# A change to a kernel

A Trainium2 kernel in raw Bass. Each change is traced through the code before it is run; then its result is given, and at the end why.

## The inputs

From the reference program:

~~~python
D_MODEL = 1024
BATCH = 1
SEQ = 2048
DEPTH = 1
DEC_BATCH = 1
DEC_SEQ = 64
PAST_LEN = 4096
CHUNK = 64
D_MIX = D_MODEL
ATTN_HEADS = 8
ATTN_KV_HEADS = 2
HEAD_DIM = 64
ATTN_GROUP = ATTN_HEADS // ATTN_KV_HEADS
ATTN_DIM = ATTN_HEADS * HEAD_DIM
KV_DIM = ATTN_KV_HEADS * HEAD_DIM
WINDOW = 128
GLA_HEADS = 4
GLA_DK = 32
GLA_DV = 64
GLA_KDIM = GLA_HEADS * GLA_DK
GLA_VDIM = GLA_HEADS * GLA_DV
GLA_LOWRANK = 16
GLA_TAU = 16.0
CONV_DIM = D_MIX - ATTN_DIM - GLA_VDIM
CONV_WIDTH = 31
NORM_EPS = 1e-6
NEG_INF = -1e30
IN_SPLITS = (ATTN_DIM, KV_DIM, KV_DIM, ATTN_DIM,
             GLA_KDIM, GLA_KDIM, GLA_VDIM, GLA_VDIM, GLA_LOWRANK,
             CONV_DIM, CONV_DIM, CONV_DIM)
IN_COLS = 2832
kernel_name = 'hybrid_streaming_encoder_step'
_drawn_inputs = setup_inputs
def setup_inputs(seed: int = 0) -> dict:
    key = jax.random.key(seed)
    ks = jax.random.split(key, 24)
    f32 = jnp.float32
    nrm = lambda k, shape, scale: jax.random.normal(k, shape, f32) * scale
    win_rows = min(WINDOW, PAST_LEN)
    return {
        'x_prompt': nrm(ks[0], (BATCH, SEQ, D_MODEL), 1.0),
        'x_sample': nrm(ks[1], (DEC_BATCH, DEC_SEQ, D_MODEL), 1.0),
        'cache_k': nrm(ks[2], (DEPTH, DEC_BATCH, win_rows, ATTN_KV_HEADS, HEAD_DIM), 1.0),
        'cache_v': nrm(ks[3], (DEPTH, DEC_BATCH, win_rows, ATTN_KV_HEADS, HEAD_DIM), 0.5),
        'state_gla': nrm(ks[4], (DEPTH, DEC_BATCH, GLA_HEADS, GLA_DK, GLA_DV), 0.5),
        'state_conv': nrm(ks[5], (DEPTH, DEC_BATCH, CONV_WIDTH - 1, CONV_DIM), 0.5),
        'norm_gain': 1.0 + nrm(ks[6], (DEPTH, D_MODEL), 0.05),
        'w_in': nrm(ks[7], (DEPTH, D_MODEL, IN_COLS), D_MODEL ** -0.5),
        'q_norm_gain': 1.0 + nrm(ks[8], (DEPTH, HEAD_DIM), 0.05),
        'k_norm_gain': 1.0 + nrm(ks[9], (DEPTH, HEAD_DIM), 0.05),
        'attn_sinks': nrm(ks[10], (DEPTH, ATTN_HEADS), 0.5),
        'gla_w_gate_up': nrm(ks[11], (DEPTH, GLA_LOWRANK, GLA_KDIM), GLA_LOWRANK ** -0.5),
        'gla_b_gate': nrm(ks[12], (DEPTH, GLA_KDIM), 0.1),
        'gla_norm_gain': 1.0 + nrm(ks[13], (DEPTH, GLA_DV), 0.05),
        'conv_w': nrm(ks[14], (DEPTH, CONV_WIDTH, CONV_DIM), CONV_WIDTH ** -0.5),
        'conv_b': nrm(ks[15], (DEPTH, CONV_DIM), 0.02),
        'conv_ln_gain': 1.0 + nrm(ks[16], (DEPTH, CONV_DIM), 0.05),
        'conv_ln_bias': nrm(ks[17], (DEPTH, CONV_DIM), 0.02),
        'conv_w_pw': nrm(ks[18], (DEPTH, CONV_DIM, CONV_DIM), CONV_DIM ** -0.5),
        'conv_b_pw': nrm(ks[19], (DEPTH, CONV_DIM), 0.02),
        'w_out': nrm(ks[20], (DEPTH, D_MIX, D_MODEL), D_MIX ** -0.5),
    }
def setup_inputs(seed=0):
    import zlib
    import numpy as np
    out = dict(_drawn_inputs(seed))
    spreads = {}
    factors = {'q_norm_gain': 23.857,
     'attn_sinks': 57.84,
     'gla_norm_gain': 3.987,
     'conv_b': 8.0,
     'conv_ln_gain': 5.26,
     'conv_ln_bias': 28.061,
     'conv_b_pw': 8.0}
    for name, (base, spread) in spreads.items():
        noise = np.random.default_rng([zlib.crc32(name.encode()), seed]).standard_normal(out[name].shape)
        drawn = base * np.exp(spread * noise) if base else spread * noise
        out[name] = __import__('jax').numpy.asarray(drawn.astype(out[name].dtype))
    for name, factor in factors.items():
        out[name] = (out[name] * factor).astype(out[name].dtype)
    return out
~~~

## The kernel

This version passes the check below. Parts that the changes do not touch are left out, as marked.

~~~python
from contextlib import ExitStack
import numpy as np
import concourse.bass as bass
from concourse import mybir
ALU = mybir.AluOpType
ACT = mybir.ActivationFunctionType
AX = mybir.AxisListType
F32 = mybir.dt.float32
F32R = mybir.dt.float32r
BF16 = mybir.dt.bfloat16
U16 = mybir.dt.uint16
U32 = mybir.dt.uint32
P = 128
D = 1024
KT = D // P
SEQ = 2048
DEC = 64
CHUNK = 64
TILES = SEQ // P + 1
LAST = TILES - 1
HEADS, KVH, HD = 8, 2, 64
GROUP = HEADS // KVH
GH, GK, GV, LR = 4, 32, 64, 16
CW = 31
HIST = CW - 1
CD = 256
CJ = CD // P
# ... lines 28 to 34 left out
CHUNKS_B = [[CGL, CV], [GLR, GVC], [GGC, CG], [GQK]]
WIDTH_A = [sum(w for _, w in c) for c in CHUNKS_A]
# ... lines 37 to 42 stand in the diff
STAGE_AT = (0, 512, 1280, 1792)
P_DVE, P_ACT = (0, 1, 2, 4, 6), (3, 5, 7)
# ... lines 45 to 47 left out
OUTS = [(1, SEQ, D), (1, DEC, D), (1, 1, P, KVH, HD), (1, 1, P, KVH, HD), (1, 1, GH, GK, GV), (P, CJ, HIST),
# ... lines 49 to 66 left out
def need(eng, sem, count):
    if isinstance(count, int) and count <= 0:
        return
    eng.wait_ge(sem, count)
def width(b):
    return WIDE if b == 0 else 256
def groups(b):
    if b < 0 or b >= NB:
        return []
    return [(0, 0, 256, (0, 1)), (1, 256, DEC, (2,))] if b == 0 else [(b + 1, 0, 256, (0, 1))]
def groups_before(b):
    return 0 if b <= 0 else b + 1
def tiles(b):
    return [i for _, _, _, own in groups(b) for i in own]
def tile_no(b, i):
    return i if b == 0 else 2 * b + 1 + i
# ... lines 83 to 91 left out
SLOT = slots()
# ... lines 93 to 102 left out
ORDER = banks()
BANK = {s: n % 3 for n, s in enumerate(ORDER)}
# ... lines 105 to 115 left out
W_OUT = KT * sum(WIDTH_B[:3])
W_COLS = W_OUT + 4 * D
def build(nc, ins, consts, x_T, outs):
# ... lines 119 to 124 left out
    def sb(name, shape, dt=F32, ctx=es):
        return ctx.enter_context(nc.sbuf_tensor(name, shape, dt))
    def sem(name):
        return es.enter_context(nc.semaphore(name))
    with es:
        whi = sb("whi", [P, W_COLS], F32R)
        wlo = sb("wlo", [P, W_COLS], F32R)
        ident = sb("ident", [P, P])
# ... lines 133 to 137 left out
        res = [sb(f"res{i}", [P, D]) for i in range(2)]
# ... lines 139 to 180 left out
        ckcat = sb("ckcat", [P, KVH, 2, P], F32R, ea)
        ea.close()
# ... lines 183 to 188 stand in the diff
        ub = [sb("ub0", [P, CJ, UB])]
        gvt = sb("gvt", [P, 3, 256])
# ... lines 191 to 194 left out
        ybg, ybc = [[sb(f"yb{s}{i}", [P, CJ, WIDE], F32R) for i in ("h", "l")] for s in ("g", "c")]
# ... lines 196 to 199 left out
        acc = sb("acc", [P, CJ, U1 - U0 + DEC])
# ... lines 201 to 216 left out
        on = sb("on", [P, 3, 256])
# ... lines 218 to 221 left out
        mv = sb("mv", [P, 3, 2])
        mve = sb("mve", [P, 3])
        rs = sb("rs", [P, 3])
        cn = on
        cl = sb("cl", [P, CJ, WIDE])
# ... lines 227 to 238 left out
        T = [es.enter_context(nc.psum_tensor(f"T{i}", [P, 512], F32)) for i in range(3)]
        J = [es.enter_context(nc.psum_tensor(f"J{i}", [P, 512], F32)) for i in range(3)]
        S = [es.enter_context(nc.psum_tensor(f"S{i}", [P, 512], F32)) for i in range(2)]
        f = lambda t: t.bitcast(F32)
        def weights(col, width):
            if isinstance(col, tuple):
                return w2hi[:, col[0]:col[0] + width], w2lo[:, col[0]:col[0] + width]
            return whi[:, col:col + width], wlo[:, col:col + width]
# ... lines 247 to 264 left out
        A, B = Pass("a", CHUNKS_A, (0, 1, 2)), Pass("b", CHUNKS_B, (0, 1, 2, 3))
# ... lines 266 to 285 left out
        c_hi, c_lo, c_psum, c_taken = sem("cache_hi"), sem("cache_lo"), sem("cache_psum"), sem("cache_taken")
        slot_done = sem("projection_or_output_done")
        k_taken = sem("gla_k_taken")
        xb_loaded, params_ready = sem("x_pair_loaded"), sem("params_ready")
        states_stored, u_stored, u_copied = sem("states_stored"), sem("u_stored"), sem("u_copied")
        gv_taken, lr_psum, lr_T = sem("v_taken"), sem("lowrank_psum"), sem("lowrank_T")
        z_psum, z_parts, z_exp, z_ln, la_ready = (sem("gate_logit_psum"), sem("gate_logit_parts"),
                                                 sem("gate_logit_exp"), sem("gate_logit_ln"), sem("log_decay_ready"))
# ... lines 294 to 296 left out
        kT_psum, ke_taken, a_psum, a_masked = (sem("gla_kT_psum"), sem("gla_k_end_taken"), sem("gla_scores_psum"),
                                               sem("gla_scores_masked"))
        su_psum, go_psum, g_state = sem("gla_state_psum"), sem("gla_o_psum"), sem("gla_state_ready")
        go_sq, go_ss, go_ms, go_r, go_n = (sem("gla_o_squared"), sem("gla_o_sums"), sem("gla_o_mean"),
                                           sem("gla_o_rinv"), sem("gla_o_normed"))
        oT_psum, yg_ready, yg_hi, yg_lo = sem("gla_oT_psum"), sem("gla_y_ready"), sem("gla_y_hi"), sem("gla_y_lo")
# ... lines 303 to 305 left out
        cT_psum, bn_step, ln_mean, ln_r, cn_ready = (sem("cT_psum"), sem("ln_step"), sem("ln_mean"), sem("ln_rinv"),
                                                    sem("conv_normed"))
        cnT_psum, cl_ready, cth_ready, cs_ready = (sem("cnT_psum"), sem("ln_affine_ready"), sem("conv_tanh"),
                                                  sem("conv_silu"))
        pw_psum, yc_ready, yc_hi, yc_lo = sem("pw_psum"), sem("conv_y_ready"), sem("conv_y_hi"), sem("conv_y_lo")
# ... lines 311 to 317 left out
        def load_weights(eng, ps, first, last):
            for n, (part, k, what, col, width) in list(enumerate(ps.pieces))[first:last]:
# ... lines 320 to 323 left out
                dst = stage(stage_of(ps, n))
                if part == "in":
                    at = 0
# ... lines 327 to 364 left out
        def x_rows(src_p, src_s, t, cols=slice(0, D)):
# ... lines 366 to 374 left out
        def load_x(t):
            need(nc.sync, x_stored[t.par], 16 * t.half)
            src, rows = (xT_s[:, :, :], DEC) if t.n == LAST else (xT_p[t.n], P)
# ... lines 378 to 381 left out
        def load_pair(b):
# ... lines 383 to 388 left out
            for i in tiles(b):
                n, w = (TILES - 1, DEC) if i == 2 else (2 * b + i, P)
                nc.sync.dma_start(xbraw[:, :, i * P:i * P + w], xs[n, :, :, 0:w]).then_inc(xb_loaded, 16)
        def pair_cols(b, i):
            return slice(i * P, i * P + (DEC if i == 2 else P))
        def split_pair_hi(b, i):
            nc.scalar.wait_ge(xb_loaded, 16 * (tile_no(b, 0) + len(tiles(b))))
            cols = pair_cols(b, i)
            nc.scalar.activation(xbh[:, :, cols], xbraw[:, :, cols], ACT.Copy).then_inc(xb_hi, 1)
        def split_pair_lo(b, i):
            nc.vector.wait_ge(xb_hi, tile_no(b, i) + 1)
            cols = pair_cols(b, i)
            nc.vector.tensor_tensor(xbl[:, :, cols], xbraw[:, :, cols], f(xbh[:, :, cols]), ALU.subtract).then_inc(
                xb_lo, 1)
        def out_rows(b, i, cols=slice(0, D)):
            if i == 2:
                return slice(DEC, P), ys[0, 0:DEC, cols]
            return slice(0, P), yp[0, (2 * b + i) * P:(2 * b + i + 1) * P, cols]
        def load_res_b(b, i):
            n = tile_no(b, i)
# ... lines 409 to 421 stand in the diff
                nc.sync.wait_ge(ps.wlo, 3 * KT)
            if ps is A:
                src, rows = x_rows(io["x_prompt"], io["x_sample"], t)
            else:
                src, rows = x_rows(yp, ys, t)
            nc.sync.dma_start(res[t.par][0:rows, :], src).then_inc(ps.res_loaded[t.par], 16)
        def store_out(ps, t):
            for h in range(2):
                need(nc.sync, ps.out_added, 2 * t.n + h + 1)
                dst, rows = x_rows(yp, ys, t, slice(h * 512, (h + 1) * 512))
                nc.sync.dma_start(dst, res[t.par][0:rows, h * 512:(h + 1) * 512]).then_inc(
# ... lines 433 to 471 left out
        def project(ps, t, c, bank, half=None):
# ... lines 473 to 479 left out
            ks = range(KT) if half is None else range(half * KT // 2, (half + 1) * KT // 2)
            for k in ks:
                hi, lo = weights((k * width,) if c == 3 else base + k * width, width)
# ... lines 483 to 489 left out
        def output(ps, t, h, bank):
            if h == 0:
                nc.tensor.wait_ge(ps.y_lo, (t.n + 1) * (2 if ps is A else 1))
            if t.fixed and t.n == 0:
                nc.tensor.wait_ge(ps.wlo, len(ps.pieces))
            for k in range(4):
                col = W_OUT + k * D + h * 512
                hi, lo = weights(col, 512)
# ... lines 498 to 501 left out
        def add_out(ps, t, h, bank):
            if h == 0:
                nc.vector.wait_ge(ps.res_loaded[t.par], 16 * (t.half + 1))
            nc.vector.wait_ge(ps.out_psum, 2 * t.n + h + 1)
            dst = res[t.par][:, h * 512:(h + 1) * 512]
            nc.vector.tensor_tensor(dst, bank[:, :], dst, ALU.add).then_inc(ps.out_added, 1)
# ... lines 508 to 513 stand in the diff
            return buf[:, 0:CJ * w].rearrange("p (j n) -> p j n", n=w)
        def over_tiles(eng, body):
# ... lines 516 to 522 stand in the diff
            return {"cgl": (th_ready, 2 * b + j + 1), "cv": (u_ready, 2 * b + j + 1),
                    "gv": (gv_taken, 2 * (tile_no(b, j) + 1)), "gg": (gate_raw, 4 * b + j + 1),
                    "cg": (gate_raw, 4 * b + j + 3), "gk": (k_taken, b + 1), "gq": (q_ready, b + 1),
# ... lines 526 to 532 stand in the diff
        def when(t, *steps):
            for s in steps if t.real() else ():
# ... lines 535 to 538 left out
        def _(sp):
            sp.dma_start(gain[:, :], io["norm_gain"][0].rearrange("(k p) -> p k", p=P)).then_inc(first_consts, 16)
# ... lines 541 to 545 left out
            sp.dma_start(ident[:, :], ident_d).then_inc(ident_loaded, 16)
# ... lines 547 to 557 left out
            def body_a(t):
# ... lines 559 to 578 left out
                if t.fixed and t.n + 1 in (LAST - 1, LAST):
                    rows = P if t.n + 1 == LAST - 1 else DEC
                    k_dst, v_dst = (pk_o, pv_o) if rows == P else (sk_o, sv_o)
                    sp.wait_ge(n_step, 5 * (t.n + 2))
# ... lines 583 to 592 left out
            over_tiles(sp, body_a)
            load_weights(sp, B, 3 * KT, 4 * KT)
            for b in range(NB + 1):
                p = b - 1
                if b == NB:
                    sp.wait_ge(u_copied, 2)
                    sp.dma_start(pc_o, ust[:, 0, :, :]).then_inc(u_stored, 16)
# ... lines 600 to 606 stand in the diff
                if b == 0:
                    sp.wait_ge(u_copied, 1)
# ... lines 609 to 614 stand in the diff
                for i in tiles(p):
                    if i == 2:
                        load_res_b(p, i)
                    store_out_b(p, i)
                if b in (0, NB - 1):
                    st, dst, n = (sts, ss_o, 2) if b == 0 else (stp, ps_o, TILES - 1)
                    sp.wait_ge(g_state, n + 1)
                    for h in range(GH):
                        sp.dma_start(dst[0, 0, h], st[h * GK:(h + 1) * GK, h * GV:(h + 1) * GV]).then_inc(
                            states_stored, 16)
            for i in range(2):
                sp.wait_ge(B.out_stored[i], 32 * ((TILES + 1 - i) // 2))
            sp.wait_ge(states_stored, 16 * 8)
            sp.wait_ge(u_stored, 16 * 2)
        @block.gpsimd
        def _(pool):
# ... lines 631 to 654 left out
            def o_rinv(g):
                gi, _, w, own = g
                a, e = own[0] * GH, own[-1] * GH + GH
                rows = slice(0, min(w, P))
                pool.wait_ge(go_ss, gi + 1)
                need(pool, go_n, gi)
                nc.gpsimd.tensor_tensor(oms[rows, a:e], oss[rows, a:e], eps_h[rows, a:e], ALU.add).then_inc(go_ms, 1)
                pool.wait_ge(go_ms, gi + 1)
                nc.gpsimd.tensor_tensor(orr[rows, a:e], oms[rows, a:e], mhalf[rows, a:e], ALU.pow).then_inc(go_r, 1)
            def ln_rinv(g):
                gi, _, w, own = g
                a, e = own[0], own[-1] + 1
                rows = slice(0, min(w, P))
                pool.wait_ge(bn_step, 2 * gi + 2)
                nc.gpsimd.tensor_tensor(mve[rows, a:e], mv[rows, a:e, 1], eps_3[rows, a:e], ALU.add).then_inc(ln_mean, 1)
                pool.wait_ge(ln_mean, gi + 1)
                need(pool, cn_ready, gi)
                nc.gpsimd.tensor_tensor(rs[rows, a:e], mve[rows, a:e], mhalf[rows, a:e], ALU.pow).then_inc(ln_r, 1)
            def gate(b, n):
                w, at = width(b), 4 * b + n
                dst = (ggate if n < 2 else cgate[b % 2])[:, n % 2, 0:w]
                pool.wait_ge(gate_raw, at + 1)
                nc.gpsimd.tensor_tensor(dst, dst, graw[n % 2][:, 0:w], ALU.mult).then_inc(gate_mul, 1)
                pool.wait_ge(gate_mul, at + 1)
# ... lines 679 to 691 stand in the diff
            def glu_tanh(b, j):
                n = SLOT["cgl", b, j]
                act.wait_ge(slot_done, n + 1)
                need(act, u_ready, 2 * b + j)
                nc.scalar.activation(th[:, 0:width(b)], bank_of("cgl", b, j)[:, 0:width(b)], ACT.Tanh, scale=0.5).then_inc(
                    th_ready, 1)
            def body_a(t):
# ... lines 699 to 722 left out
                if t.real():
                    def qk_taken(n):
                        act.wait_ge(qkT_psum, 3 * t.n + n + 1)
                        src = (T[2], T[1], T[0])[n][:, :].rearrange("p (a b) -> p a b", b=P)
# ... lines 727 to 827 left out
            def o_square(g):
                gi, _, w, own = g
                rows = slice(0, min(w, P))
                bank = T[0] if own == (2,) else S[1]
                act.wait_ge(go_psum, go_count(g))
                need(act, cnT_psum, groups_before(max(gi - 1, 0)))
                nc.scalar.activation(on[rows, own[0]:own[-1] + 1, :], bank[rows, 0:256 * len(own)].rearrange(
                    "p (i n) -> p i n", n=256), ACT.Square).then_inc(go_sq, 1)
# ... lines 836 to 875 left out
            def take_kend(b):
# ... lines 877 to 881 left out
                last.then_inc(ke_taken, 1)
            def q_blocks(b):
                act.wait_ge(q_ready, b + 1)
                need(act, a_psum, tile_no(b, 0))
# ... lines 886 to 889 left out
            def conv_silu(g):
# ... lines 891 to 897 stand in the diff
                    nc.scalar.activation(cl[:, j, off:off + w], bank[:, j * 256:j * 256 + w], ACT.Identity,
                                         scale=convp[:, 1, j:j + 1], bias=convp[:, 2, j:j + 1]).then_inc(cl_ready, 1)
                act.wait_ge(cl_ready, 2 * gi + 2)
                nc.scalar.activation(cth[:, :, off:off + w], cl[:, :, off:off + w], ACT.Tanh, scale=0.5).then_inc(
                    cth_ready, 1)
            def y_hi(g, src, dst, scale, ready, done):
                gi, off, w, own = g
                act.wait_ge(ready, gi + 1)
                b = max(gi - 1, 0)
                if b == 0:
                    act.wait_ge(B.wlo, 4 * KT if dst is ybg else len(B.pieces))
                    act.wait_ge(A.out_psum, 2 * TILES)
                else:
                    act.wait_ge(slot_done, SLOT["out", b - 1, 2 * tiles(b - 1)[-1] + 1] + 1)
# ... lines 912 to 918 stand in the diff
                    glu_tanh(b, 0)
                    glu_tanh(b, 1)
                if b == 1:
                    act.wait_ge(A.out_psum, 2 * TILES)
                    split_hi(B, OUT_HI, OUT_HI + 2)
                for g in done:
                    y_hi(g, on_y(g), ybg, 4.0, yg_ready, yg_hi)
                for i in tiles(b):
# ... lines 927 to 929 left out
                if b == 0:
                    act.wait_ge(A.y_lo, 2 * TILES)
# ... lines 932 to 954 left out
                for g in done:
                    y_hi(g, cl[:, :, g[1]:g[1] + g[2]], ybc, 0.25, yc_ready, yc_hi)
                if cur:
                    take_kend(b)
# ... lines 959 to 964 stand in the diff
        @block.vector
        def _(dve):
# ... lines 967 to 971 left out
            def glu(b, j):
                n = SLOT["cv", b, j]
                dve.wait_ge(slot_done, n + 1)
# ... lines 975 to 978 left out
                nc.vector.scalar_tensor_tensor(ub[b % 2][:, j, U0:U0 + 256], th[:, 0:256], 1.0, bank_of("cv", b, j)[:, 0:256],
                                               ALU.add, ALU.mult).then_inc(u_ready, 1)
            def y_lo_half(t, g):
                dve.wait_ge(A.y_hi, 2 * t.n + g + 1)
                nc.vector.tensor_tensor(ylo[:, 2 * g:2 * g + 2, :], osum[:, 2 * g:2 * g + 2, :],
                                        f(yhi[:, 2 * g:2 * g + 2, :]), ALU.subtract).then_inc(A.y_lo, 1)
            def body_a(t):
                t1, t2 = t + 1, t + 2
                def scores_max(n):
                    for e in range(2):
                        h = 2 * n + e
                        cols = slice(0, P) if t.fixed and t.n == 0 else slice(0, 2 * P)
# ... lines 991 to 1142 left out
            def conv(b, a, e):
                frames = UB - HIST if b == 0 else 256
                for n in range(a, e):
                    tap, j = n // CJ, n % CJ
                    src = ub[b % 2][:, j, tap:tap + frames]
                    w = cwh[:, j, tap:tap + 1]
                    if tap == 0:
                        if j == 0:
                            dve.wait_ge(u_ready, 2 * b + 2)
                            dve.wait_ge(hist_ready, b + 1)
                            need(dve, cT_psum, groups_before(b))
                        nc.vector.tensor_scalar(acc[:, j, 0:frames], src, w, convp[:, 0, j:j + 1], ALU.mult,
                                                ALU.add).then_inc(conv_step, 1)
                    else:
                        dve.wait_ge(conv_step, 2 * CW * b + n - 1)
                        nc.vector.scalar_tensor_tensor(acc[:, j, 0:frames], src, w, acc[:, j, 0:frames], ALU.mult,
                                                       ALU.add).then_inc(conv_step, 1)
            def u_out(b):
                i, at = (0, 256) if b == NB - 1 else (1, UB - HIST)
# ... lines 1162 to 1164 left out
            def o_sums(g):
                gi, _, w, own = g
                rows = slice(0, min(w, P))
                dve.wait_ge(go_sq, gi + 1)
                nc.vector.tensor_reduce(oss[rows, own[0] * GH:own[-1] * GH + GH],
                                        on[rows, own[0]:own[-1] + 1, :].rearrange("p i (h d) -> p (i h) d", d=GV), AX.X,
                                        ALU.add).then_inc(go_ss, 1)
            def o_norm(g):
                gi, _, w, own = g
                rows = slice(0, min(w, P))
                n = len(own) * GH
                bank = T[0] if own == (2,) else S[1]
                dve.wait_ge(go_r, gi + 1)
                nc.vector.tensor_tensor(
                    on[rows, own[0]:own[-1] + 1, :].rearrange("p i (h d) -> p (i h) d", d=GV),
                    bank[rows, 0:256 * len(own)].rearrange("p (h d) -> p h d", d=GV),
                    orr[rows, own[0] * GH:own[0] * GH + n].unsqueeze(2).to_broadcast([rows.stop, n, GV]),
                    ALU.mult).then_inc(go_n, 1)
            def y_gla(g):
                gi, off, w, own = g
# ... lines 1185 to 1191 stand in the diff
                gi, off, w, own = g
                dve.wait_ge(hi, gi + 1)
                nc.vector.scalar_tensor_tensor(dst[1][:, :, off:off + w], src, scale, f(dst[0][:, :, off:off + w]),
                                               ALU.mult, ALU.subtract).then_inc(done, 1)
            def ln_stats(g):
                gi, _, w, own = g
                rows = slice(0, min(w, P))
                dve.wait_ge(cT_psum, gi + 1)
                for n, i in enumerate(own):
                    last = nc.vector.bn_stats(bst[rows, i, :], (T[2] if own == (2,) else S[0])[rows, 256 * n:256 * n + 256])
                last.then_inc(bn_step, 1)
                dve.wait_ge(bn_step, 2 * gi + 1)
                for i in own:
                    last = nc.vector.bn_aggr(mv[rows, i, :], bst[rows, i, :])
                last.then_inc(bn_step, 1)
            def ln_scale(g):
                gi, _, w, own = g
# ... lines 1209 to 1217 stand in the diff
                gi, off, w, own = g
                dve.wait_ge(cth_ready, gi + 1)
                nc.vector.scalar_tensor_tensor(cth[:, :, off:off + w], cth[:, :, off:off + w], 1.0, cl[:, :, off:off + w],
                                               ALU.add, ALU.mult).then_inc(cs_ready, 1)
            def y_conv(g):
                gi, off, w, own = g
                b = max(gi - 1, 0)
                dve.wait_ge(pw_psum, gi + 1)
                dve.wait_ge(gate_done, 4 * b + 4)
                for j in range(CJ):
                    last = nc.vector.scalar_tensor_tensor(cl[:, j, off:off + w], T[2][:, j * 256:j * 256 + w],
                                                          bpw2[:, j:j + 1], cgate[b % 2][:, j, off:off + w], ALU.add,
                                                          ALU.mult)
                last.then_inc(yc_ready, 1)
            def logit_parts(b):
                w = width(b)
                dve.wait_ge(z_psum, b + 1)
                nc.vector.tensor_scalar(zm[:, 0:w], T[1][:, 0:w], 0.0, 0.0625, ALU.min, ALU.mult).then_inc(z_parts, 1)
# ... lines 1236 to 1271 left out
                nc.vector.scalar_tensor_tensor(qt[:, 0:w], bank_of("gq", b, 0)[:, 0:w], GK ** -0.5, e1[:, 0:w], ALU.mult,
                                               ALU.mult).then_inc(q_ready, 1)
# ... lines 1274 to 1278 left out
            def mask_scores(b, i):
                n = tile_no(b, i)
                bank = S[0] if i == 1 else T[2]
# ... lines 1282 to 1289 left out
                last.then_inc(a_masked, 1)
            def state(b, i):
                n = tile_no(b, i)
                st = sts if i == 2 else stp
                dve.wait_ge(su_psum, n + 1)
                dve.wait_ge(go_psum, n + 1)
                at = 256 * (i % 2)
                for h in range(GH):
                    rows, cols = slice(h * GK, (h + 1) * GK), slice(h * GV, (h + 1) * GV)
                    last = nc.vector.scalar_tensor_tensor(st[rows, cols], st[rows, cols], dec[rows, i:i + 1],
                                                          T[1][rows, at + h * GV:at + (h + 1) * GV], ALU.mult, ALU.add)
                last.then_inc(g_state, 1)
            def add(b, i, h):
                n = SLOT["out", b, 2 * i + h]
                m = tile_no(b, i)
                rows = slice(DEC, P) if i == 2 else slice(0, P)
# ... lines 1306 to 1312 stand in the diff
            nc.vector.tensor_scalar(cwh[:, :, :], convw[:, :, :], 0.5, None, ALU.mult).then_inc(params_ready, 1)
            nc.vector.tensor_scalar(bpw2[:, :], bpw[:, :], 2.0, None, ALU.mult).then_inc(params_ready, 1)
            dve.wait_ge(params_ready, 2)
# ... lines 1316 to 1325 stand in the diff
                if cur:
# ... lines 1327 to 1333 stand in the diff
                        ln_stats(g)
                if b == 1:
                    split_lo(B, OUT_LO, OUT_LO + 2)
                if cur:
                    if b > 0:
                        glu(b, 1)
                    if b in (0, NB - 1):
                        u_out(b)
                for g in done:
                    y_gla(g)
                for g in done:
# ... lines 1345 to 1351 stand in the diff
                    y_lo(g, on_y(g), ybg, 4.0, yg_hi, yg_lo)
# ... lines 1353 to 1370 stand in the diff
                for g in done:
                    y_conv(g)
# ... lines 1373 to 1395 stand in the diff
                    add(p, 0, 1)
                if cur:
                    mask_scores(b, 0)
                    mask_scores(b, 1)
                if b == 0:
                    add_out(A, Tile(0, LAST), 1, bank_of("outa", LAST, 1))
                    state(b, 0)
                    split_pair_lo(1, 0)
                    state(b, 1)
                    mask_scores(b, 2)
# ... lines 1406 to 1417 stand in the diff
                    add(p, 1, 1)
                    conv(b, 45, 48)
                    state(b, 1)
                else:
                    add(p, 1, 0)
                    add(p, 1, 1)
# ... lines 1424 to 1427 left out
        def _(pe):
            def project_b(kind, b, j):
                w = width(b)
                c, at = {"cgl": (0, 0), "cv": (0, 256), "gg": (2, 0), "cg": (2, 256), "gq": (3, 0), "gk": (3, P)}[kind]
                at += j * P
                bank = empty_bank(kind, b, j)
                if (kind, j) == ("cgl", 0):
                    pe.wait_ge(xb_lo, tile_no(b, 0) + len(tiles(b)))
                for k in range(KT):
# ... lines 1437 to 1439 left out
                    hi, lo = weights(col, P)
# ... lines 1441 to 1566 left out
            def project_v(b, i):
                at = WIDE - P if i == 2 else i * P
                bank = empty_bank("gv", b, i)
                if b == 0:
                    pe.wait_ge(B.wlo, KT * 2)
                for k in range(KT):
                    hi, lo = weights(KT * B.widths[0] + k * B.widths[1], B.widths[1])
# ... lines 1574 to 1576 left out
                last.then_inc(slot_done, 1)
            def output_b(b, i, h):
                at = WIDE - P if i == 2 else i * P
                bank = empty_bank("out", b, 2 * i + h)
                if i == 0 and h == 0:
                    pe.wait_ge(yg_lo, groups_before(b + 1))
                    pe.wait_ge(yc_lo, groups_before(b + 1))
                for k in range(4):
                    hi, lo = weights(W_OUT + k * D + h * 512, 512)
                    yh, yl = (ybg, ybc)[k // 2]
                    for m, (y, wt) in enumerate(((yh, hi), (yh, lo), (yl, hi))):
# ... lines 1588 to 1601 stand in the diff
                gi, off, w, own = g
                b = max(gi - 1, 0)
                pe.wait_ge(conv_step, 2 * CW * (b + 1))
# ... lines 1605 to 1610 stand in the diff
                        at = U1 - U0 if i == 2 else i * P
                        last = nc.tensor.transpose(bank[0:rows, n * 256 + j * P:n * 256 + (j + 1) * P],
                                                   acc[:, j, at:at + rows], ident[:, :])
# ... lines 1614 to 1633 stand in the diff
                                                cth[:, k, off:off + w], start=(k == 0), stop=(k == CJ - 1))
                last.then_inc(pw_psum, 1)
            def lowrank_T(b):
                if b == 0:
                    pe.wait_ge(zeros_b, 5)
                pe.wait_ge(gv_taken, 2 * (tile_no(b, 0) + len(tiles(b))))
                for i in tiles(b):
# ... lines 1641 to 1644 left out
            def gate_logits(b):
# ... lines 1646 to 1649 left out
                nc.tensor.matmul(T[1][:, 0:width(b)], wup[:, :], glrT[:, 0:width(b)], start=True, stop=True).then_inc(
# ... lines 1651 to 1660 left out
            def scores(b, i):
                bank = S[0] if i == 1 else T[2]
# ... lines 1663 to 1685 left out
            def gla_o(b, i):
                n = tile_no(b, i)
                rows = DEC if i == 2 else P
                st, bank = (sts, T[0][0:rows, 0:256]) if i == 2 else (stp, S[1][:, i * 256:(i + 1) * 256])
                pe.wait_ge(qf_ready, b + 1)
                pe.wait_ge(a_masked, n + 1)
                if i == 0:
                    need(pe, cl_ready, 2 * groups_before(b))
                if i < 2:
                    need(pe, g_state, n)
                nc.tensor.matmul(bank, qt[:, i * P:i * P + rows], st[:, :], start=True, stop=False,
                                 skip_group_check=True)
                for h in range(GH):
                    last = nc.tensor.matmul(bank[:, h * GV:(h + 1) * GV], asb[0:rows, i % 2, h, 0:rows],
                                            gvt[0:rows, i, h * GV:(h + 1) * GV], start=False, stop=(h == GH - 1),
                                            skip_group_check=True)
# ... lines 1702 to 1708 stand in the diff
                    project_b("cgl", b, 1)
                    project_b("cv", b, 1)
                if b == 1:
                    project_v(b, 0)
                for g in done:
                    if g[3] != (2,):
                        conv_T(g)
# ... lines 1716 to 1758 left out
                if cur:
                    scores(b, 0)
                    scores(b, 1)
                if prev:
                    output_b(p, 1, 0)
                if cur:
                    state_update(b, (0, 1))
# ... lines 1766 to 1773 stand in the diff
                        gla_o(b, 2)
                if p == 0:
                    output_b(p, 2, 0)
                    output_b(p, 2, 1)
def shape_constants():
# ... lines 1779 to 1784 left out
    ident = np.eye(P, dtype=np.float32)
# ... lines 1786 to 1816 left out
    bias, ident, reset, mask = shape_constants()
# ... lines 1818 to 1834 left out
~~~

## The check

Each version is built for the chip and then run in the instruction-level simulator with its race detector on. The run must end, and the outputs must be finite and agree with the reference within bounds. A version can fail by a data race, a semaphore race, a deadlock, NaN or inf, wrong values, a read of memory that it has not written, or a refusal by the build. The simulator fills memory that was never written with NaN and refuses most reads of bytes that still belong to an earlier tile.

## Change 1, to the kernel above

~~~diff
--- before.py
+++ after.py
@@ -37,6 +37,9 @@
 WIDTH_B = [sum(w for _, w in c) for c in CHUNKS_B]
 NB = SEQ // 256
 WIDE = 256 + DEC
+END = NB
+CONV = (0, 3, 16, 18, 22, 30, 33, 36, 40, 42, 45, 48)
+CONV_END = (0, 4, 24, 28, 34, 48, 52, 56, 62, 62, 62, 62)
 U0, U1 = HIST, HIST + 256 + HIST
 UB = U1 + DEC
 STAGES = 4
@@ -183,6 +186,7 @@
         xbh = sb("xbh", [P, KT, WIDE], F32R)
         eb = ExitStack()
         xbraw = sb("xbraw", [P, KT, WIDE], F32, eb)
+        res_end = [xbraw[:, :, :].rearrange("p k n -> p (k n)")[:, i * D:(i + 1) * D] for i in range(2)]
         eb.close()
         xbl = sb("xbl", [P, KT, WIDE], F32R)
         th = sb("th", [P, 3 * P])
@@ -409,13 +413,18 @@
             need(nc.sync, B.out_stored[n % 2], 32 * (n // 2))
             rows, src = out_rows(b, i)
             nc.sync.dma_start(res[n % 2][rows, :], src).then_inc(B.res_loaded[n % 2], 16)
+        def load_res_end(i):
+            rows, src = out_rows(NB - 1, i)
+            nc.sync.dma_start(res_end[i], src).then_inc(B.res_loaded[tile_no(NB - 1, i) % 2], 16)
+        def res_of(b, n):
+            return res_end[(n - 1) % 2] if b == NB - 1 else res[n % 2]
         def store_out_b(b, i):
             n = tile_no(b, i)
             for h in range(2):
                 cols = slice(h * 512, (h + 1) * 512)
                 nc.sync.wait_ge(B.out_added, 2 * n + h + 1)
                 rows, dst = out_rows(b, i, cols)
-                nc.sync.dma_start(dst, res[n % 2][rows, cols]).then_inc(B.out_stored[n % 2], 16)
+                nc.sync.dma_start(dst, res_of(b, n)[rows, cols]).then_inc(B.out_stored[n % 2], 16)
         def load_res(ps, t):
             need(nc.sync, ps.out_stored[t.par], 32 * t.half)
             if ps is A and t.fixed and t.n == 0:
@@ -508,6 +517,8 @@
         def go_count(g):
             gi, _, _, own = g
             return own[-1] + 1 if gi < 2 else tile_no(gi - 1, own[-1]) + 1
+        def cn_of(g, i):
+            return acc[:, i, 0:256] if g[0] == END else cn[:, i, :]
         def on_y(g):
             gi, _, w, own = g
             buf = on[:, own[0]:own[-1] + 1, :].rearrange("p i n -> p (i n)")
@@ -516,7 +527,7 @@
             for c in range(-2, TILES + 1):
                 body(Tile(0, c))
         def bank_of(kind, b, i):
-            return J[BANK[kind, b, i]]
+            return S[0] if (kind, b, i) == ("out", NB - 1, 3) else J[BANK[kind, b, i]]
         def emptied(kind, b, j):
             if kind in ("in", "outa"):
                 return (A.taken[j], b + 1) if kind == "in" else (A.out_added, 2 * b + j + 1)
@@ -526,7 +537,7 @@
                     "out": (B.out_added, 2 * tile_no(b, 0) + j + 1)}[kind]
         def empty_bank(kind, b, i):
             n = ORDER.index((kind, b, i))
-            if n >= 3:
+            if n >= 3 and (kind, b, i) != ("out", NB - 1, 3):
                 nc.tensor.wait_ge(*emptied(*ORDER[n - 3]))
             return bank_of(kind, b, i)
         B0 = Tile(0, 0)
@@ -600,7 +611,7 @@
                 if b == 1:
                     for i in range(2):
                         sp.wait_ge(A.out_stored[i], 32 * ((TILES + 1 - i) // 2))
-                for i in tiles(p)[0:2]:
+                for i in tiles(p)[0:2] if b < NB else []:
                     load_res_b(p, i)
                 if b == 1:
                     load_weights(sp, B, 4 * KT + 2, len(B.pieces))
@@ -609,6 +620,10 @@
                     sp.dma_start(sc_o, ust[:, 1, :, :]).then_inc(u_stored, 16)
                 if b + 1 < NB:
                     load_pair(b + 1)
+                if b == NB - 1:
+                    sp.wait_ge(slot_done, SLOT["gq", b, 0] + 1)
+                    for i in range(2):
+                        load_res_end(i)
                 if b == 0:
                     load_weights(sp, B, 4 * KT, 4 * KT + 2)
                     store_out(A, Tile(0, LAST))
@@ -679,13 +694,16 @@
                 nc.gpsimd.tensor_tensor(dst, dst, graw[n % 2][:, 0:w], ALU.add).then_inc(gate_done, 1)
             pool.wait_ge(zeros_b, 5)
             for b in range(NB + 1):
-                for g in groups(b - 1):
+                for g in groups(b - 1) if b < NB else []:
                     o_rinv(g)
-                for g in groups(b - 1):
+                for g in groups(b - 1) if b < NB else []:
                     ln_rinv(g)
                 if b < NB:
                     for n in range(4):
                         gate(b, n)
+                if b == NB - 1:
+                    ln_rinv(groups(b)[0])
+                    o_rinv(groups(b)[0])
         @block.scalar
         def _(act):
             act.wait_ge(first_consts, 16)
@@ -891,7 +909,7 @@
                 gi, off, w, own = g
                 if gi == 0:
                     act.wait_ge(consts_b, N_CONSTS_B)
-                bank = T[0] if own == (2,) else S[1]
+                bank = T[0] if own == (2,) or gi == END else S[1]
                 act.wait_ge(cnT_psum, gi + 1)
                 need(act, yc_lo, groups_before(max(gi - 1, 0)))
                 for j in range(CJ):
@@ -912,7 +930,7 @@
                 nc.scalar.activation(dst[0][:, :, off:off + w], src, ACT.Copy, scale=scale).then_inc(done, 1)
             OUT_HI = 4 * KT
             for b in range(NB + 1):
-                cur, done = b < NB, groups(b - 1)
+                cur, done = b < NB, groups(b - 1) if b < NB else []
                 for g in done:
                     o_square(g)
                 if cur and b > 0:
@@ -959,6 +977,12 @@
                     if b == 0:
                         act.wait_ge(zeros_b, 5)
                     q_blocks(b)
+                if b == NB - 1:
+                    g = groups(b)[0]
+                    conv_silu(g)
+                    o_square(g)
+                    y_hi(g, cl[:, :, 0:256], ybc, 0.25, yc_ready, yc_hi)
+                    y_hi(g, on_y(g), ybg, 4.0, yg_ready, yg_hi)
                 if b + 1 < NB:
                     split_pair_hi(b + 1, 0)
                     split_pair_hi(b + 1, 1)
@@ -1185,7 +1209,7 @@
                 b = max(gi - 1, 0)
                 dve.wait_ge(oT_psum, gi + 1)
                 dve.wait_ge(gate_done, 4 * b + 2)
-                nc.vector.scalar_tensor_tensor(on_y(g), T[2][:, :].rearrange("p (j n) -> p j n", n=256)[:, :, 0:w],
+                nc.vector.scalar_tensor_tensor(on_y(g), T[1 if gi == END else 2][:, :].rearrange("p (j n) -> p j n", n=256)[:, :, 0:w],
                                                glagain[:, 0:1], ggate[:, :, off:off + w], ALU.mult, ALU.mult).then_inc(
                                                    yg_ready, 1)
             def y_lo(g, src, dst, scale, hi, done):
@@ -1209,9 +1233,9 @@
                 rows = slice(0, min(w, P))
                 bank = T[2] if own == (2,) else S[0]
                 dve.wait_ge(ln_r, gi + 1)
-                dve.wait_ge(yg_lo, gi + 1)
+                need(dve, yg_lo, gi if gi == END else gi + 1)
                 for n, i in enumerate(own):
-                    last = nc.vector.tensor_scalar(cn[rows, i, :], bank[rows, 256 * n:256 * n + 256], mv[rows, i, 0:1],
+                    last = nc.vector.tensor_scalar(cn_of(g, i)[rows, :], bank[rows, 256 * n:256 * n + 256], mv[rows, i, 0:1],
                                                    rs[rows, i:i + 1], ALU.subtract, ALU.mult)
                 last.then_inc(cn_ready, 1)
             def conv_gate(g):
@@ -1306,7 +1330,7 @@
                 if h == 0:
                     dve.wait_ge(B.res_loaded[m % 2], 16 * (m // 2 + 1))
                 dve.wait_ge(slot_done, n + 1)
-                dst = res[m % 2][rows, h * 512:(h + 1) * 512]
+                dst = res_of(b, m)[rows, h * 512:(h + 1) * 512]
                 nc.vector.tensor_tensor(dst, bank_of("out", b, 2 * i + h)[rows, :], dst, ALU.add).then_inc(B.out_added, 1)
             split_lo(B, 5 * STAGES, 6 * STAGES)
             dve.wait_ge(consts_b, N_CONSTS_B)
@@ -1316,10 +1340,12 @@
             OUT_LO = 4 * KT
             for b in range(NB + 1):
                 p = b - 1
-                cur, prev, done = b < NB, b > 0, groups(b - 1)
+                cur, prev, done = b < NB, b > 0, groups(b - 1) if b < NB else []
+                at = CONV_END if b == NB - 1 else CONV
+                taps = lambda n: conv(b, at[n], at[n + 1])
                 for g in done:
                     o_sums(g)
-                if prev:
+                if prev and cur:
                     conv(p, 48, 52)
                 for g in done:
                     o_norm(g)
@@ -1327,7 +1353,7 @@
                     history(b)
                 if cur and b > 0:
                     glu(b, 0)
-                if prev:
+                if prev and cur:
                     conv(p, 52, 2 * CW)
                 for g in done:
                     if g[3] != (2,):
@@ -1345,7 +1371,7 @@
                     if g[3] == (2,):
                         ln_stats(g)
                 if cur:
-                    conv(b, 0, 3)
+                    taps(0)
                 if b == 0:
                     split_lo(B, 3 * KT, 4 * KT)
                 for g in done:
@@ -1353,18 +1379,18 @@
                 for g in done:
                     ln_scale(g)
                 if cur:
-                    conv(b, 3, 16)
+                    taps(1)
                 for g in done:
                     if g[3] != (2,):
                         conv_gate(g)
                 if cur:
-                    conv(b, 16, 18)
+                    taps(2)
                     logit_parts(b)
                 for g in done:
                     if g[3] == (2,):
                         conv_gate(g)
                 if cur:
-                    conv(b, 18, 22)
+                    taps(3)
                     decay_sums(b)
                 if b == 1:
                     split_lo(B, OUT_LO + 2, OUT_LO + 4)
@@ -1373,23 +1399,23 @@
                 if b == 1:
                     split_lo(B, OUT_LO + 4, OUT_LO + 6)
                 if cur:
-                    conv(b, 22, 30)
+                    taps(4)
                 if b == 1:
                     split_lo(B, OUT_LO + 6, OUT_LO + 8)
                 for g in done:
                     y_lo(g, cl[:, :, g[1]:g[1] + g[2]], ybc, 0.25, yc_hi, yc_lo)
                 if cur:
                     k_scaled(b)
-                    conv(b, 30, 33)
+                    taps(5)
                     q_scaled(b)
-                    conv(b, 33, 36)
+                    taps(6)
                     q_full(b)
                 if b == 0:
                     add_out(A, Tile(0, LAST), 0, bank_of("outa", LAST, 0))
                 if prev:
                     add(p, 0, 0)
                 if cur:
-                    conv(b, 36, 40)
+                    taps(7)
                 if b == 0:
                     dve.wait_ge(zeros_b, 5)
                 if prev:
@@ -1406,12 +1432,25 @@
                     split_pair_lo(1, 1)
                     state(b, 2)
                     conv(b, 40, 48)
+                elif b == NB - 1:
+                    g = groups(b)[0]
+                    add(p, 1, 0)
+                    state(b, 0)
+                    add(p, 1, 1)
+                    ln_stats(g)
+                    state(b, 1)
+                    ln_scale(g)
+                    conv_gate(g)
+                    o_sums(g)
+                    o_norm(g)
+                    y_conv(g)
+                    y_lo(g, cl[:, :, 0:256], ybc, 0.25, yc_hi, yc_lo)
+                    y_gla(g)
+                    y_lo(g, on_y(g), ybg, 4.0, yg_hi, yg_lo)
                 elif cur:
-                    if b + 1 < NB:
-                        split_pair_lo(b + 1, 0)
+                    split_pair_lo(b + 1, 0)
                     add(p, 1, 0)
-                    if b + 1 < NB:
-                        split_pair_lo(b + 1, 1)
+                    split_pair_lo(b + 1, 1)
                     conv(b, 40, 42)
                     state(b, 0)
                     conv(b, 42, 45)
@@ -1588,14 +1627,38 @@
                         last = nc.tensor.matmul(bank[:, :], y[:, k % 2, at:at + P], wt, start=(k == 0 and m == 0),
                                                 stop=(k == 3 and m == 2))
                 last.then_inc(slot_done, 1)
+            def output_end(b):
+                for s in range(4):
+                    if s == 0:
+                        pe.wait_ge(yc_lo, groups_before(b + 1))
+                    bank = empty_bank("out", b, s)
+                    if s == 3:
+                        pe.wait_ge(cn_ready, groups_before(b + 1))
+                    output_half(bank, s // 2, s % 2, (2, 3))
+                o_T(groups(b)[0])
+                pe.wait_ge(yg_lo, groups_before(b + 1))
+                for s in range(4):
+                    output_half(bank_of("out", b, s), s // 2, s % 2, (0, 1)).then_inc(slot_done, 1)
+            def output_half(bank, i, h, ks):
+                for k in ks:
+                    hi, lo = weights(W_OUT + k * D + h * 512, 512)
+                    yh, yl = (ybg, ybc)[k // 2]
+                    for m, (y, wt) in enumerate(((yh, hi), (yh, lo), (yl, hi))):
+                        last = nc.tensor.matmul(bank[:, :], y[:, k % 2, i * P:(i + 1) * P], wt,
+                                                start=(k == 2 and m == 0), stop=(k == 1 and m == 2),
+                                                skip_group_check=True)
+                return last
             def o_T(g):
                 gi, off, w, own = g
+                bank = T[1 if gi == END else 2]
                 pe.wait_ge(go_n, gi + 1)
                 need(pe, yg_ready, gi)
+                if gi == END:
+                    pe.wait_ge(g_state, TILES)
                 rows = min(w, P)
                 for n, i in enumerate(own):
                     for j in range(CJ):
-                        last = nc.tensor.transpose(T[2][:, j * 256 + n * P:j * 256 + n * P + rows],
+                        last = nc.tensor.transpose(bank[:, j * 256 + n * P:j * 256 + n * P + rows],
                                                    on[0:rows, i, j * P:(j + 1) * P], ident[0:rows, 0:rows])
                 last.then_inc(oT_psum, 1)
             def conv_T(g):
@@ -1605,6 +1668,8 @@
                 bank = T[2] if own == (2,) else S[0]
                 if own == (2,):
                     pe.wait_ge(yg_ready, gi + 1)
+                if gi == END:
+                    pe.wait_ge(a_masked, TILES)
                 rows = min(w, P)
                 for n, i in enumerate(own):
                     for j in range(CJ):
@@ -1614,20 +1679,24 @@
                 last.then_inc(cT_psum, 1)
             def cn_T(g):
                 gi, off, w, own = g
-                bank = T[0] if own == (2,) else S[1]
+                bank = T[0] if own == (2,) or gi == END else S[1]
                 pe.wait_ge(cn_ready, gi + 1)
+                if gi == END:
+                    pe.wait_ge(ke_taken, NB)
                 rows = min(w, P)
                 for n, i in enumerate(own):
                     for j in range(CJ):
                         last = nc.tensor.transpose(bank[:, j * 256 + n * P:j * 256 + n * P + rows],
-                                                   cn[0:rows, i, j * P:(j + 1) * P], ident[0:rows, 0:rows])
+                                                   cn_of(g, i)[0:rows, j * P:(j + 1) * P], ident[0:rows, 0:rows])
                 last.then_inc(cnT_psum, 1)
             def pointwise(g):
                 gi, off, w, own = g
                 pe.wait_ge(cs_ready, gi + 1)
-                pe.wait_ge(yg_ready, groups_before(max(gi - 1, 0) + 1))
+                pe.wait_ge(yg_ready, gi if gi == END else groups_before(max(gi - 1, 0) + 1))
                 need(pe, yc_ready, gi)
                 pe.wait_ge(cn_ready, groups_before(max(gi - 1, 0) + 1))
+                if gi == END:
+                    pe.wait_ge(a_masked, TILES)
                 for j in range(CJ):
                     for k in range(CJ):
                         last = nc.tensor.matmul(T[2][:, j * 256:j * 256 + w], wpw[:, k, j * P:(j + 1) * P],
@@ -1702,7 +1771,10 @@
                 last.then_inc(go_psum, 1)
             for b in range(NB + 1):
                 p = b - 1
-                cur, prev, done = b < NB, b > 0, groups(b - 1)
+                cur, prev, done = b < NB, b > 0, groups(b - 1) if b < NB else []
+                if b == NB:
+                    output_end(p)
+                    break
                 if cur and b > 0:
                     project_b("cgl", b, 0)
                     project_b("cv", b, 0)
@@ -1766,8 +1838,13 @@
                     gla_o(b, 0)
                 if prev:
                     output_b(p, 1, 1)
+                if b == NB - 1:
+                    conv_T(groups(b)[0])
                 if cur:
                     gla_o(b, 1)
+                    if b == NB - 1:
+                        cn_T(groups(b)[0])
+                        pointwise(groups(b)[0])
                     if b == 0:
                         scores(b, 2)
                         state_update(b, (2,))
~~~

### Trace

1. Diff, hunk by hunk.
 - Constants: `END = NB = 8`, `CONV`, and `CONV_END`, which reaches 62 taps by index 8.
 - `res_end`: two 1024-column views of flattened `xbraw`.
 - `load_res_end`, `res_of`: the last pair's residuals move to `res_end`. `B.res_loaded`, `B.out_added`, `B.out_stored` are reused.
 - `cn_of`: normed conv goes to `acc` for the last group.
 - `bank_of`, `empty_bank`: the last output uses `S[0]`.
 - SP: no `load_res_b` at b = 8; `load_res_end` at b = 7 behind `slot_done`.
 - Pool and ACT: the last group moves into b = 7; `conv_silu` reads `T[0]`.
 - DVE: `y_gla` reads `T[1]`, `ln_scale` waits one `yg_lo` less, taps are tabulated, and a b = 7 tail is added.
 - PE: `output_end`, `output_half`; waits and banks for `o_T`, `conv_T`, `cn_T`, `pointwise`.

2. `res_end` bytes. `xbraw` holds 8 × 320 = 2560 floats a partition, and two views take 2048, so they are in bounds. `eb.close()` precedes `xbl`, which has the same shape, so `xbl` probably reuses these bytes. Could PE still read pair 7's `xbl` when the DMA lands? SP has `sp.wait_ge(slot_done, SLOT["gq", b, 0] + 1)`. PE increments `slot_done` in program order, and MATMULs complete in order by the Trainium skill's tensor engine page. The table of slots is left out; the consumers run `k_scaled` then `q_scaled`, which agrees with gq being the last projection. No `split_pair_lo(8, ...)` exists. The bytes appear free.

3. Parity of the names. `tile_no(7,0)` = 15 and `tile_no(7,1)` = 16. `res_of(7,15)` is `res_end[0]` and `res_of(7,16)` is `res_end[1]`, matching `load_res_end(0)` and `(1)`. The increments go to `B.res_loaded[1]` and `[0]`. Final totals: odd tiles 1..15 give 8 × 16 = 128, and `add` for m = 15 waits 16 × 8 = 128. Even tiles 0..16 give 144, and m = 16 waits 144. The totals agree.

4. Are the intermediate waits on `B.res_loaded` still unambiguous? Middle trip: `load_res_b` has `need(nc.sync, B.out_stored[n % 2], 32 * (n // 2))`. For n = 13 that is 192, i.e. tiles 1, 3, 5, 7, 9, 11 fully stored. A stored tile 11 means its `add` ran, so its wait on `res_loaded[1]` had passed before load 13 was issued. Only one load per parity is in flight.

5. Last trips. At SP's b = 7: `load_res_b(6,0)` issues load 13 on `res_loaded[1]`, and `load_res_b(6,1)` issues load 14 on `res_loaded[0]`. `load_pair` is skipped. SP then waits for gq of pair 7 and issues load 15 on `res_loaded[1]` and load 16 on `res_loaded[0]`. `load_res_end` contains no `need` on `out_stored`: the old `load_res_b(7,0)` would have waited 32 × 7 = 224, which meant tile 13 added and stored. That wait went with the move to separate buffers.

6. Does the `slot_done` wait imply load 13 has landed? The first reader of load 13 is DVE's `add(6,0,0)`, with `dve.wait_ge(B.res_loaded[m % 2], 16 * (m // 2 + 1))` = 112. In DVE's program at b = 7 that comes after `q_scaled(b)`, which reads the gq bank, and `q_full(b)`. So gq's `slot_done` precedes that wait. PE's gq needs projection operands and an emptied bank; DVE cannot have emptied an output bank of pair 6 before `q_full`, so no bank wait of gq can depend on load 13. Nothing printed makes gq depend on load 13.

7. Values. Loads 1 to 11 leave `res_loaded[1]` at 96. Loads 13 and 15 can then both be in flight, each adding 16, while DVE waits for 112. Any 16 of those 32 increments satisfy it. Does the common SP queue order them? The Trainium skill's DMA page says the up to 16 engines finish independently and completion is not FIFO per issuing engine. It names this very case, two DMAs in flight sharing one semaphore, where the earlier wait passes on the later one's increments. One engine may have finished both loads while another has finished neither. DVE could then add into `res[1]` rows that load 13 has not filled. Tile 14 repeats it: `res_loaded[0]` stands at 112, the wait is for 128, and loads 14 and 16 both feed it. This is a semaphore race by construction, even though load 13 has normally long landed.

8. `out_stored`. Stores of 13 and 15 share a semaphore, but after the 192 and 224 needs the only remaining waits are the final totals 32 × 8 = 256 and 32 × 9 = 288. Those need every increment.

9. Deadlock around the tail. PE runs `gla_o(7,0)`, `output_b(6,1,1)`, `conv_T`, `gla_o(7,1)`, `cn_T`, `pointwise`, `output_end`. DVE has finished 62 taps by `taps(7)` (56 to 62), giving `conv_step` 496 = 2 × 31 × 8. `gla_o(7,1)` needs `g_state` 16, from `state(7,0)`, which needs only `gla_o(7,0)`. `ln_scale` follows `state(7,1)`. ACT runs `conv_silu`, `o_square`, `y_hi` for conv, `y_hi` for GLA; DVE runs `conv_gate`, `o_sums`, `o_norm`, `y_conv`, `y_lo`, `y_gla`, `y_lo`. Pool's `ln_rinv` then `o_rinv` matches. `o_T` follows the first pass and feeds `y_gla`. No cycle in printed lines.

10. Banks. `conv_T` and `pointwise` wait `a_masked` 17, which frees `S[0]` and `T[2]`. `cn_T` into `T[0]` waits `ke_taken` 8. `o_T` into `T[1]` waits `g_state` 17. The fourth output in `S[0]` waits `cn_ready` 9, after `ln_scale` read it. `S[1]` keeps GLA output until `o_norm`. Each is closed by its own line.

11. Split accumulation. `output_half` starts at `k == 2 and m == 0` and stops at `k == 1 and m == 2`. Between the two passes only `o_T` writes, to `T[1]`, so the open groups in the J banks and `S[0]` keep their bits. `cn_of` overwrites `acc` only after `ln_stats`, hence after `conv_T` read it.

12. Weighing. Values, banks and instruction order hold in printed lines. The standing fault is step 7: `load_res_end` reuses `B.res_loaded` without ordering after the loads for tiles 13 and 14. The missing order holds on every schedule, so a detector that looks at ordering should report it at the DVE waits for 112 or 128. The remaining doubt is whether DMAs of one queue are treated as ordered. The forecast is a semaphore race.

Verdict before the run: it fails with a semaphore race (chance of passing: 25 in 100).

### Result

The version failed with a semaphore race.

~~~text
SemaphoreRace: DVE (I-6251) waits for semaphore $133 res_loaded_b1 >= 112, which can be met by SP (I-540) (incremented it to 112) and also by SP (I-544) (incremented it to 128): on hardware the wait may pass after either.
~~~

## Trying a fix

Step 7 found it: 112 on `res_loaded_b1` is the wait of `add(6, 0, 0)` for tile 13, and I-544 is likely tile 15's load. `load_res_end` must first wait for the earlier loads of its parity: 112 and, for tile 14's twin race, 128.

~~~diff
--- before.py
+++ after.py
@@ -415,6 +415,8 @@
             nc.sync.dma_start(res[n % 2][rows, :], src).then_inc(B.res_loaded[n % 2], 16)
         def load_res_end(i):
+            n = tile_no(NB - 1, i)
             rows, src = out_rows(NB - 1, i)
-            nc.sync.dma_start(res_end[i], src).then_inc(B.res_loaded[tile_no(NB - 1, i) % 2], 16)
+            nc.sync.wait_ge(B.res_loaded[n % 2], 16 * (n // 2))
+            nc.sync.dma_start(res_end[i], src).then_inc(B.res_loaded[n % 2], 16)
         def res_of(b, n):
             return res_end[(n - 1) % 2] if b == NB - 1 else res[n % 2]
~~~

Loads of tiles 15 and 16 are now issued only after all increments up to 112 and 128 have arrived, so they cannot satisfy the vector engine's earlier waits. The awaited loads were issued earlier in the same SP trip and depend on nothing later, so no deadlock arises. The remaining risk is a second fault behind this one, such as the reuse of the bytes of `xbl`, whose last readers rest on left-out lines. Chance of passing: 82 in 100.

The patched version passed the check.

The pass confirms that holding each new load until the earlier ones of its parity have landed removes the race; the patched version was not run on a chip. The patch cures the fault and gives up the overlap of the load of tile 15 with that of tile 13, and of the load of tile 16 with those of tiles 13 and 14; the loads of tiles 14 and 15 may still overlap, on two semaphores. The one added wait serves both parities, and no run tested either alone. The reuse of the bytes of `xbl` passed as it stands.

## Why change 1 failed

The Trainium skill's DMA page decides: the up to 16 engines of a DMA finish independently, so two DMAs in flight on one semaphore can satisfy the earlier wait. Before the change, `need(nc.sync, B.out_stored[n % 2], 32 * (n // 2))` in `load_res_b` kept them apart.

On a chip (not run) DVE could add stale rows of `res[1]`, though load 13 would usually have landed long before.

The trace in hindsight. The forecast was right. Step 7 decided it, on the counts of steps 3 to 5, and they recount. The checker stopped at the first pair; tile 14's pair rests on the same arithmetic.

Recounted, one clause is false: step 9 says that `state(7,0)` needs only `gla_o(7,0)`, but `state` also has `dve.wait_ge(su_psum, n + 1)`, here 16. PE issues `state_update(b, (0, 1))` before `gla_o(b, 0)`, so the step's conclusion stands.

Step 2 rested on the left-out slot table, step 6 on left-out lines of `q_scaled` and the projections. The result settles step 12's doubt: one queue does not order two DMAs' increments for the checker. Steps 9 to 11, on deadlock, banks and accumulation, agree in their conclusions with the patched version's pass.

To carry over. When a load moves to a new buffer and so drops its wait for the old buffer to be free, check whether that wait also kept two DMAs from being in flight on one semaphore.
